# A change to a kernel

A Trainium2 kernel in raw Bass. Each change is traced through the code before it is run; then its result is given, and at the end why.

## The inputs

From the reference program:

~~~python
D_MODEL = 1024
BATCH = 1
SEQ = 256
DEPTH = 1
N_HEADS = 8
HEAD_DIM = 64
ATTN_WIDTH = N_HEADS * HEAD_DIM
IDX_HEADS = 8
IDX_DIM = 64
TOPK_MAX = 256
Q_BLOCK = 128
CONV_CH = 512
CONV_WIDTH = 31
D_FF = -(-8 * D_MODEL // (3 * 256)) * 256
N_MOD = 6
EPS = 1e-6
CHUNK = 64
N_MEM = 256
ROPE_THETA = 10000.0
NEG = -1e30
A_HEADS = 4
A_DK = 64
A_DV = 2 * A_DK
A_QK_W = A_HEADS * 2 * A_DK
A_WIDTH = A_HEADS * A_DV
B_HEADS = 8
B_DH = 64
B_WIDTH = B_HEADS * B_DH
B_LEFT_CHUNKS = 8
B_MAX_REL = 256
X_HEADS = 4
X_DH = D_MODEL // X_HEADS
D_FF_2 = -(-(8 * D_MODEL) // (3 * 256)) * 256
OFF_QA = 0
OFF_KA = OFF_QA + A_QK_W
OFF_VA = OFF_KA + A_QK_W
OFF_QB = OFF_VA + A_WIDTH
OFF_KB = OFF_QB + B_WIDTH
OFF_VB = OFF_KB + B_WIDTH
OFF_GA = OFF_VB + B_WIDTH
OFF_GB = OFF_GA + D_MODEL
IN_COLS = OFF_GB + D_MODEL
_drawn_inputs = setup_inputs
def setup_inputs(seed=0):
    out = dict(first_inputs(seed))
    for name, value in second_inputs(seed + 1).items():
        if name != "x":
            out[name + "_2"] = value
    return out
def setup_inputs(seed=0):
    import zlib
    import numpy as np
    out = dict(_drawn_inputs(seed))
    spreads = {}
    factors = {'norm_mix_g': 4.509,
     'b_dw': 6.16,
     'conv_ln_g': 8.0,
     'conv_ln_b': 8.0,
     'norm_ffn_g': 7.095,
     'lam_q1_2': 8.0,
     'lam_k1_2': 3.133,
     'rel_bias_2': 7.682,
     'norm_cross_g_2': 8.0,
     'norm_mem_g_2': 7.19,
     'lam_q2_2': 3.784,
     'lam_k2_2': 2.764,
     'norm_ffn_g_2': 8.0}
    for name, (base, spread) in spreads.items():
        noise = np.random.default_rng([zlib.crc32(name.encode()), seed]).standard_normal(out[name].shape)
        drawn = base * np.exp(spread * noise) if base else spread * noise
        out[name] = __import__('jax').numpy.asarray(drawn.astype(out[name].dtype))
    for name, factor in factors.items():
        out[name] = (out[name] * factor).astype(out[name].dtype)
    return out
~~~

## The kernel

This version passes the check below. Parts that the changes do not touch are left out, as marked.

~~~python
from contextlib import ExitStack
import concourse.bass as bass
from concourse import mybir
from concourse.alu_op_type import AluOpType as ALU
F32 = mybir.dt.float32
F32R = mybir.dt.float32r
ACT = mybir.ActivationFunctionType
AX_X = mybir.AxisListType.X
P = 128
SEQ = 256
TT = SEQ // P
D = 1024
# ... lines 13 to 19 left out
HEADS, DH = 8, 64
# ... lines 21 to 23 left out
CG = 4
# ... lines 25 to 33 left out
E_QA, E_KA, E_VA, E_QB, E_KB, E_VB, E_GA, E_GB = 0, 512, 1024, 1536, 2048, 2560, 3072, 4096
# ... lines 35 to 37 left out
IN2_COLS = (E_QB, E_KB, E_QA, E_KA, E_VB)
def constants(np):
    parts = {}
    i = np.arange(P)
    parts["ident"] = np.eye(P)
    parts["ones"] = np.ones((P, P))
    parts["half"] = np.full((P, KD), -0.5)
    parts["mean512"] = np.full((P, P), 1.0 / 512)
    rel = i[None, :] - i[:, None]
    parts["rel"] = np.concatenate([rel - P, rel], 1) * 8.0
    parts["causal"] = np.concatenate([np.zeros((P, P)), np.where(rel <= 0, 0.0, NEG)], 1)
    late = (i[None, :] // 64) > (i[:, None] // 64)
    parts["chunk"] = np.concatenate([np.zeros((P, P)), np.where(late, -8e30, 0.0)], 1)
# ... lines 51 to 55 left out
    at, n = {}, 0
    for name, a in parts.items():
        at[name] = (n, n + a.shape[1])
# ... lines 59 to 93 left out
    return max(q for q in range(p) if not native(q) and split_count(q) == split_count(p) - RING) + 1
N_H1, N_H2, N_FINAL1, N_M2, N_CR, N_F2, N_FINAL2 = range(7)
F_OF = {N_H1: 0, N_H2: 1, N_M2: 2, N_CR: 3, N_F2: 4}
V_MIX, V_FFN, V_MIX2, V_CROSS, V_MEM, V_FFN2, V_CLG, V_CLB, V_BDW, V_SUB, V_ADA = \
    0, 8, 16, 24, 32, 40, 48, 52, 56, 60, 61
V_ROWS = V_ADA + 48
FILL = (2,) + (1,) * 14 + (0,)
ADA_AT = (0, 1, 2, 7, 8, 9, 10, 11)
MIXED = (("h", E_VA), ("k", W), ("h", E_GA), ("h", E_GA + W), ("h", E_GB), ("h", E_GB + W), ("v", 0))
# ... lines 103 to 109 stand in the diff
LATE_TILES = {11: 1, 12: 1, 13: 1, 14: 1, 15: 3}
def filled(n, fill=FILL):
    return sum(fill[:max(n, 0)])
def build(nc, a, out):
    import numpy as np
    table, cols = constants(np)
    const_dram = nc.inline_tensor(table, name="shape_constants")
    cursor = [16512]
    def region(nbytes):
        at = cursor[0]
        cursor[0] += (nbytes + 31) // 32 * 32
        return at
    def sb(name, shape, dtype=F32, at=None):
        n = 4
        for s in shape[1:]:
            n *= s
        return nc.alloc_sbuf_tensor_at(name, shape, dtype, offset=region(n) if at is None else at)
# ... lines 127 to 132 left out
    z_at = region(2 * KF * SEQ * 4)
# ... lines 134 to 138 left out
    f_at = region(KD * SEQ * 4)
    f_h1 = sb("feature_rows_early", [P, KD, SEQ], at=f_at)
    mem_hi = sb("mem_hi", [P, KD, SEQ], F32R, at=f_at)
    m_at = region(KD * SEQ * 4)
    mem_lo = sb("mem_lo", [P, KD, SEQ], F32R, at=m_at)
    ada_start += [sb("ada_start4", [P, BLK], at=m_at), sb("ada_start5", [P, BLK], at=f_at)]
    g_at = region(2 * D * 4)
# ... lines 146 to 151 left out
    def C(name, lo=0, hi=None):
        c0, c1 = cols[name]
        return const[:, c0 + lo:(c1 if hi is None else c0 + hi)]
    ident, ones, mean512 = C("ident"), C("ones"), C("mean512")
# ... lines 156 to 163 left out
    wi_s = sb("index_weights", [P, TT, HEADS])
    lam = sb("lambda_parts", [P, 4, 64])
    kiT = sb("kiT", [P, SEQ])
    u_at = region(24576)
# ... lines 168 to 176 left out
    conv_in = sb("conv_in", [P, CG, PAD + SEQ], at=u_at + 14336)
    conv_out = sb("conv_out", [P, CG, SEQ], at=u_at + 14336 + 4576)
    conv_sq = sb("conv_sq", [P, CG, SEQ], at=u_at + 8192)
    qaT = sb("qaT", [P, CG, SEQ], at=u_at)
    kaT = sb("kaT", [P, CG, SEQ], at=u_at + 4096)
    qbT = sb("qbT", [P, CG, SEQ], at=u_at + 8192)
    kbT = sb("kbT", [P, CG, SEQ], at=u_at + 12288)
    rel_rows = sb("rel_bias_rows", [P, HEADS, SEQ], at=u_at + 16384)
    mem_rows = sb("mem_rows", [P, TT, D], at=u_at + 16384)
# ... lines 186 to 198 stand in the diff
    conv_lo = sb("conv_lo", [P, CG, SEQ], F32R, at=z_at + (IN1 + C_QI) * 4)
    ff_act = sb("silu_rows", [P, TT, GW], at=w_at)
    ff_hid = sb("hidden_rows", [P, TT, GW], at=w_at + 2048)
    tmp_rows = sb("tmp_rows", [P, TT, W], at=w_at + 4096)
    assert cursor[0] <= 229344, cursor[0]
    y_rows = z[:, :, C_V:C_V + W]
    y2_rows = z[:, :, W:2 * W]
    k_rows = mem_v = z[:, :, E_QB:E_QB + D]
    merged = z[:, :, 0:D]
    bank = [nc.alloc_psum_tensor(f"bank{i}", [P, W], F32) for i in range(8)]
# ... lines 209 to 231 left out
    sem = Named()
    FAMILIES = [("attention", ("a1_", "b_", "d_", "x_"),
                 {n: (16, 16, 8, 8) for n in ("scores", "turned", "pT", "pv")}
# ... lines 235 to 248 left out
    def after(tag, name, value):
        _, tags, counts = family(tag)
        base = sum(counts[name][:tags.index(tag)]) if name in counts else 0
        return event(tag, name), base + value
# ... lines 253 to 266 left out
        if n == 11:
            return ada_tail[:]
        if n == 10 or 16 <= n < 20:
            return ada_start[4 + n % 2][:]
        return ada_late[n % 2][:] if 12 <= n < 16 else ada_raw[:, n % 2, :]
    def ada_signal(n):
        return (ada_start_landed[n], 16) if n < 8 else (ada_landed[n % 2], 16 * ((n - 8) // 2 + 1))
    def pe_tiles(n):
# ... lines 275 to 281 stand in the diff
    @block.sync
    def _(sp):
        sp.dma_start(c_cols[:], a["c"].rearrange("o (k p) -> p (o k)", p=P), allow_slow_non_contiguous=True).then_inc(sem["c_landed"], 16)
        early = cols["half"][1]
        sp.dma_start(const[:, 0:early], const_dram[:, 0:early]).then_inc(sem["const_landed"], 16)
        rows = [("norm_mix_g", V_MIX, 8), ("norm_ffn_g", V_FFN, 8), ("norm_mix_g_2", V_MIX2, 8),
                ("norm_cross_g_2", V_CROSS, 8), ("norm_mem_g_2", V_MEM, 8), ("norm_ffn_g_2", V_FFN2, 8),
                ("conv_ln_g", V_CLG, 4), ("conv_ln_b", V_CLB, 4), ("b_dw", V_BDW, 4), ("subln_g_2", V_SUB, 1),
# ... lines 290 to 295 left out
        def load(b, src, wide=None, i=0, step=0):
# ... lines 297 to 305 left out
            elif wide == "pair":
# ... lines 307 to 338 left out
        def load_ff(b, win, wout):
            for j in range(2):
                load(b + j, pair_src(win, 4 * j, 0), "pair")
            with sp.Fori(0, 5) as i:
                for j in range(4):
                    load(b + 2 + j, pair_src(win, 4 * (j % 2), i * 2 + (1 + j // 2)), "pair", i, 8)
# ... lines 345 to 357 left out
        src = bass.AP(tensor=rb.tensor, offset=rb.offset + 1 + P, ap=[[1, P], [2 * SEQ + 1, HEADS], [1, SEQ]])
        sp.dma_start(rel_rows[:], src).then_inc(sem["rel_landed"], 16)
# ... lines 360 to 388 left out
    def _(pool):
# ... lines 390 to 405 left out
        def rstd(n):
            pool.wait_ge(nt["mean"], n + 1)
            pool.tensor_tensor(stat[:, 4:6], stat[:, 2:4], C("half", 0, 2), ALU.pow).then_inc(nt["rstd"], 1)
# ... lines 409 to 429 left out
        pool.tensor_tensor(stat[:, 62:64], stat[:, 60:62], C("half", 0, TT), ALU.pow).then_inc(sem["ln_rstd"], 1)
# ... lines 431 to 435 left out
        pool.tensor_tensor(stat[:, 52:54], stat[:, 50:52], C("half", 0, TT), ALU.pow).then_inc(sem["mem_rstd"], 1)
# ... lines 437 to 439 left out
        pool.tensor_tensor(stat[:, 24:32], stat[:, 16:24], C("half", 0, 8), ALU.pow).then_inc(sem["sub_rstd"], 1)
        rstd(N_CR)
        rstd(N_F2)
        for t in range(TT):
            pool.wait_ge(sem["final2_mean"], t + 1)
            pool.tensor_tensor(stat[:, 6 + t:7 + t], stat[:, 4 + t:5 + t], C("half", 0, 1), ALU.pow)\
                .then_inc(sem["final2_rstd"], 1)
    @block.tensor
    def _(pe):
# ... lines 449 to 453 left out
        def piece(p, u, j, n, i=0, kbase=0, norm=None, ready=None, hidden=None, pair=None, counted=True, free=None,
                  hi=a_hi, lo=a_lo, freed_by=None):
            if native(p):
                b, half = block_of(p)
# ... lines 458 to 469 left out
            for t in range(TT):
                if j == 0 and freed_by is not None:
                    pe.wait_ge(*freed_by)
                elif j == 0 and u >= 2 and hidden is None:
                    pe.wait_ge(acc_free[t], (u - (pair is None) if free is None else free) + i * 2)
                for kk in range(2):
                    kt = 2 * j + kk
                    ps = bank[2 * (u % 2 if pair is None else pair) + t][:]
                    if native(p):
                        w = raw[:, b % RAW, half * PIECE + kk * W:half * PIECE + (kk + 1) * W]
# ... lines 480 to 488 left out
        def turn(n, src):
            for g in range(4):
# ... lines 491 to 493 left out
                for kk in range(2):
                    kt = 2 * g + kk
                    for t in range(TT):
                        last = pe.transpose(bank[4 + g][:, kk * SEQ + t * P:kk * SEQ + (t + 1) * P],
                                            src[:, t, kt * P:(kt + 1) * P], ident)
                last.then_inc(nt["turned"], 1)
        def turn_x(ready, parts=((0, 0, KD), (1, 0, KD))):
            for t, k0, k1 in parts:
                pe.wait_ge(*ready(t, k1))
                for kt in range(k0, k1):
                    last = pe.transpose(bank[4 + kt // 2][:, (kt % 2) * SEQ + t * P:(kt % 2) * SEQ + (t + 1) * P],
                                        x[:, t, kt * P:(kt + 1) * P], ident)
                    if t == TT - 1 and kt % 2:
                        last.then_inc(nt["turned"], 1)
        def hold(n, b):
            for _ in range(n):
                pe.matmul(bank[b][:, 0:SEQ], ident, const[:, 0:SEQ], start=True, stop=True)
        def turn4(b0, src_cols, src, done, n=CG):
            for g in range((n + 1) // 2):
                for kk in range(min(2, n - 2 * g)):
                    c = src_cols + (2 * g + kk) * P
                    for t in range(TT):
                        last = pe.transpose(bank[b0 + g][:, kk * SEQ + t * P:kk * SEQ + (t + 1) * P],
                                            src[:, t, c:c + P], ident)
# ... lines 518 to 540 left out
        pe.transpose(bank[3][:, 0:V_ROWS], vec_rows[0:V_ROWS, :], ident[0:V_ROWS, 0:V_ROWS])
        for g in range(CG):
            last = pe.transpose(bank[3][:, P + g * TAPS:P + (g + 1) * TAPS], tap_rows[:, g * P:(g + 1) * P],
                                ident[0:TAPS, 0:TAPS])
# ... lines 545 to 582 left out
        LOGITS = [(t, h) for t in range(TT) for h in range(HEADS)]
        def logits(n0, n1):
            for n in range(n0, n1):
                t, h = LOGITS[n]
                keys = P * (t + 1)
                if n >= 2:
                    pe.wait_ge(sem["relu_done"], n - 1)
                half = slice(64 * (h % 2), 64 * (h % 2) + 64)
                pe.matmul(bank[4 + n % 2][:, 0:keys], qiT[half, h // 2, t * P:(t + 1) * P], kiT[half, 0:keys],
# ... lines 592 to 595 left out
        for s in range(1, 6):
            for j in range(4):
                piece(P_IN1 + 4 * s + j, U_IN1 + s, j, 4)
                if (s, j) == (1, 2):
                    for t in range(TT):
                        pe.wait_ge(acc_free[t], U_SMALL + 1)
                        last = pe.transpose(bank[4][:, t * HEADS:(t + 1) * HEADS], kiT[DH:SMALL, t * P:(t + 1) * P],
                                            ident[DH:SMALL, DH:SMALL])
# ... lines 604 to 628 left out
                elif (s, j) == (4, 1):
                    logits(11, 13)
                    evicted(3)
                    pe.wait_ge(sem["mod_copied"], 3)
                    turn4(6, C_Q, z, sem["q_turned"])
                    logits(13, 14)
                elif (s, j) == (4, 2):
                    logits(14, 16)
                elif (s, j) == (5, 0):
                    evicted(4)
                    pe.wait_ge(sem["q_moved"], 2)
                    turn4(6, C_K, z, sem["k_turned"])
        def attention(tag, q, k, v_cols, pv_banks, between, first):
            def scores(n):
# ... lines 643 to 651 stand in the diff
                pe.wait_ge(*after(tag, "exp", n + 1))
                if n >= 1:
                    pe.wait_ge(*after(tag, "pT", n))
                for kt in range(t + 1):
                    last = pe.transpose(bank[6][:, kt * P:(kt + 1) * P], p_work[:, n % 2, 0, kt * P:(kt + 1) * P], ident)
                last.then_inc(event(tag, "turned"), 1)
            def values(n):
                h, t = STEPS[n]
                pe.wait_ge(*after(tag, "pT", n + 1))
                for kt in range(t + 1):
                    last = pe.matmul(bank[pv_banks + t][:, h * DH:(h + 1) * DH], pT[:, n % 2, kt, :],
                                     z[:, kt, v_cols + h * DH:v_cols + (h + 1) * DH],
                                     start=(kt == 0), stop=(kt == t))
                last.then_inc(event(tag, "pv"), 1)
# ... lines 666 to 673 stand in the diff
            if tag == "a1_":
                hold(2, 7)
            values(len(STEPS) - 1)
        def gate_pieces(n):
            for j in range(max(filled(n), 2), filled(n + 1)):
                piece(P_IN1 + 24 + j, U_IN1 + 6 + j // 4, j % 4, 4, pair=1)
        def ln_mean():
            pe.wait_ge(sem["conv_done"], CG * TAPS)
            pe.wait_ge(sem["shapes_landed"], 16)
# ... lines 683 to 695 left out
        def last_modulation(scores):
            scores(0)
            scores(1)
            piece(P_IN1 + 24, U_IN1 + 6, 0, 4, pair=1, free=U_IN1 + 5)
            evicted(5)
            piece(P_IN1 + 25, U_IN1 + 6, 1, 4, pair=1)
# ... lines 702 to 704 left out
        attention("a1_", qT, kT, C_V, 0, gate_pieces, last_modulation)
# ... lines 706 to 708 left out
        def turn_merged(tag, half):
            pe.wait_ge(*after(tag, "merged", TT * (half + 1)))
            for g in (2 * half, 2 * half + 1):
                for kk in range(2):
                    kt = 2 * g + kk
                    for t in range(TT):
                        last = pe.transpose(bank[4 + g][:, kk * SEQ + t * P:kk * SEQ + (t + 1) * P],
                                            z[:, t, kt * P:(kt + 1) * P], ident)
# ... lines 717 to 722 left out
        pe.wait_ge(*after("a1_", "max", 16))
# ... lines 724 to 775 left out
        def feed_forward(p, u, norm, tag, gate_slot=None, last_one=False):
            def turn_hidden(s, wait, i=0):
                pe.wait_ge(*after(tag, "hidden", wait + i * 4))
                for kk in range(2):
                    for t in range(TT):
                        last = pe.transpose(bank[4 + s % 2][:, kk * SEQ + t * P:kk * SEQ + (t + 1) * P],
                                            ff_hid[:, t, kk * P:(kk + 1) * P], ident)
# ... lines 783 to 812 left out
            for kt in range(2, split):
                if kt == 5 and not last_one:
                    pe.wait_ge(*after(tag, "hidden_lo", NSLAB_FF))
                    pe.wait_ge(sem["mem_landed"], 16)
                    for g in range(4):
                        for kk in range(2):
                            c = 2 * g + kk
                            for t in range(TT):
                                last = pe.transpose(bank[4 + g][:, kk * SEQ + t * P:kk * SEQ + (t + 1) * P],
                                                    mem_rows[:, t, c * P:(c + 1) * P], ident)
# ... lines 823 to 851 left out
        for j in range(3):
            piece(P_IN2 + 8 + j, U_IN2 + 2, j, 4)
            if j == 0:
# ... lines 855 to 857 left out
                turn4(4, E_QB, z, sem["t2"])
                turn4(6, E_KB, z, sem["t2"])
        piece(P_IN2 + 11, U_IN2 + 2, 3, 4)
        slab(P_IN2 + 12, U_IN2 + 3)
        for j in range(3):
            piece(P_IN2 + 16 + j, U_IN2 + 4, j, 4)
            if j == 0:
                pe.wait_ge(sem["t2_copied_act"], 2)
                pe.wait_ge(sem["t2_copied_dve"], 2)
                pe.wait_ge(sem["rope_sum"], TT)
                turn4(6, E_QA, z, sem["t2"])
        def last_input_piece(scores):
            scores(0)
# ... lines 871 to 876 stand in the diff
                  free=U_IN2 + 4 if j < 4 else None)
        def mixed_step(n):
            for j in range(filled(n, FILL2), filled(n + 1, FILL2)):
                mixed_piece(j)
# ... lines 881 to 891 stand in the diff
        def d_scores(n):
            h, t = DS[n]
            keys = P * (t + 1)
            for c in range(2):
                m = 2 * n + c
                if m >= len(D_BANKS):
                    pe.wait_ge(*after("d_", "max", m - len(D_BANKS) + 1))
                half = slice(64 * c, 64 * c + 64)
                last = pe.matmul(bank[D_BANKS[m % len(D_BANKS)]][:, 0:keys], qaT[half, h, t * P:(t + 1) * P],
                                 kaT[half, h, 0:keys], start=True, stop=True)
            last.then_inc(event("d_", "scores"), 1)
        def d_turn(n):
# ... lines 904 to 907 left out
            for kt in range(t + 1):
                last = pe.transpose(bank[6][:, kt * P:(kt + 1) * P], p_work[:, n % 2, 0, kt * P:(kt + 1) * P], ident)
            last.then_inc(event("d_", "turned"), 1)
        def d_values(n):
            h, t = DS[n]
            pe.wait_ge(*after("d_", "pT", n + 1))
            for kt in range(t + 1):
                last = pe.matmul(bank[t][:, h * P:(h + 1) * P], pT[:, n % 2, kt, :],
                                 z[:, kt, E_VA + h * P:E_VA + (h + 1) * P], start=(kt == 0), stop=(kt == t))
# ... lines 917 to 923 stand in the diff
        for n in range(len(DS)):
            if n:
                mixed_step(16 + n)
            d_turn(n)
            if n + 2 < len(DS):
                d_scores(n + 2)
            if n == 1:
                pe.wait_ge(sem["yb"], TT)
# ... lines 932 to 946 left out
        def value_piece(j):
            piece(P_V1 + j + 4 * (j // 2), U_V1, j, 4, hi=mem_hi, lo=mem_lo, pair=0, free=U_OUT2 + 1)
        def turn_q(half, b):
            for g in range(2):
                for kk in range(2):
                    kt = 4 * half + 2 * g + kk
                    for t in range(TT):
                        last = pe.transpose(bank[b + g][:, kk * SEQ + t * P:kk * SEQ + (t + 1) * P],
                                            qx_rows[:, t, kt * P:(kt + 1) * P], ident)
# ... lines 956 to 958 left out
        for j in range(4):
            piece(P_CQ + j, U_CQ, j, 4, norm=N_CR, pair=1, free=U_OUT2 + 2)
# ... lines 961 to 968 left out
        def x_scores(n):
# ... lines 970 to 978 left out
            last.then_inc(event("x_", "scores"), 1)
        def x_turn(n):
# ... lines 981 to 983 left out
            for kt in range(TT):
                last = pe.transpose(bank[6 + n % 2][:, kt * P:(kt + 1) * P], p_work[:, n % 2, 0, kt * P:(kt + 1) * P], ident)
# ... lines 986 to 993 left out
        for j in range(4):
            piece(P_CQ1 + j, U_CQ1, j, 4, pair=1, free=U_CQ + 1)
# ... lines 996 to 1014 left out
    def _(act):
        def conv(p, n=1, i=0):
            for q in range(p, p + n):
                if native(q):
                    continue
                b, half = block_of(q)
# ... lines 1021 to 1027 left out
                act.activation(w_hi[:, slot, 0:m], raw[:, b % RAW, half * PIECE:half * PIECE + m], ACT.Copy)\
# ... lines 1029 to 1039 left out
        def rows1(n, src, dst):
            act.wait_ge(nt["rstd"], n + 1)
            act.wait_ge(nt["sumsq"], TT * (n + 1))
            act.activation(dst[:, 1, :], src[:, 1, :], ACT.Copy, scale=stat[:, 5:6]).then_inc(nt["rows1"], 1)
        def features(n, f, gain, shift, first=None):
# ... lines 1045 to 1052 left out
            def rounded(g):
                act.wait_ge(nt["feat_dve" if g % 2 else "feat_act"], 2 * fi + g // 2 + 1)
                act.activation(a_hi[:, 2 * g:2 * g + 2, :], f[:, 2 * g:2 * g + 2, :], ACT.Copy).then_inc(nt["hi"], 1)
# ... lines 1056 to 1058 left out
            for g in range(1, 4):
                rounded(g)
                if first is not None:
                    conv(first + g)
        def features_x(n, gain):
            fi = F_OF[n]
            for g in range(4):
                act.wait_ge(nt["turned"], 4 * fi + g + 1)
                for kk in range(2):
                    kt = 2 * g + kk
                    last = act.activation(a_hi[:, kt, :], bank[4 + g][:, kk * SEQ:(kk + 1) * SEQ], ACT.Copy,
                                          scale=gain[:, kt:kt + 1])
                last.then_inc(nt["hi"], 1)
        def copy_pair(done, n, dst, b, copied):
            act.wait_ge(done, n)
            act.activation(dst, two(b), ACT.Copy).then_inc(copied, 1)
# ... lines 1075 to 1082 left out
        def slab_out(p, u, c, func, i=0, pair=None, scaled=False):
            for t in range(TT):
# ... lines 1085 to 1088 left out
                act.activation(z[:, t, bass.ds(i * (2 * W) + c, W)] if not isinstance(i, int) else z[:, t, c:c + W],
                               bank[2 * (u % 2 if pair is None else pair) + t][:], func,
                               scale=stat[:, 4 + t:5 + t] if scaled else 1.0).then_inc(acc_free[t], 1)
        def softmax_exp(tag, n):
            h, t = STEPS[n]
            keys = P * (t + 1)
# ... lines 1095 to 1097 left out
            act.activation(p_work[:, n % 2, 0, 0:keys], s_work[:, n % 2, 0, 0:keys], ACT.Exp, scale=-1.0,
                           bias=stat[:, 32 + n % 2:33 + n % 2], accum_out=stat[:, 36 + t * 8 + h:37 + t * 8 + h])\
                .then_inc(event(tag, "exp"), 1)
        def project_slabs(p, u, n):
            for s in range(n):
                for k in range(4):
                    if s == 4 and k == 3:
                        softmax_exp("b_", 0)
                        softmax_exp("b_", 1)
                    if s == 4 and k == 1:
                        copy_pair(sem["t2"], 5, qaT[:, 0:2, :], 6, sem["t2_copied_act"])
                    conv(p + 4 * s + 4 + k)
                    if s == 1 and k < 2:
                        copy_pair(sem["key_turned"], k + 1, mem_kT[:, 2 * k:2 * k + 2, :], 4 + k, sem["key_copied"])
                    if s == 2 and k == 0:
                        copy_pair(sem["t2"], 1, qbT[:, 0:2, :], 4, sem["t2_copied_act"])
                        copy_pair(sem["t2"], 3, kbT[:, 0:2, :], 6, sem["t2_copied_act"])
# ... lines 1115 to 1117 left out
                act.activation(z[:, 0, IN2_COLS[s]:IN2_COLS[s] + W], bank[2 * ((u + s) % 2)][:], ACT.Copy,
                               scale=stat[:, 4:5]).then_inc(acc_free[0], 1)
        def relu(n0, n1):
            for n in range(n0, n1):
                keys = P * (n // HEADS + 1)
# ... lines 1123 to 1125 left out
                act.activation(relu_t[:, n % 2, 0:keys], bank[4 + n % 2][:, 0:keys], ACT.Relu, scale=DH ** -0.5)\
                    .then_inc(sem["relu_done"], 1)
        def both(done, dst, b, copied):
            for g in range(2):
                copy_pair(done, g + 1, dst[:, 2 * g:2 * g + 2, :], b + g, copied)
        conv(P_SMALL, 4)
        slab_out(P_FIRST + 3, U_FIRST, IN1_COLS[0], ACT.Copy)
        conv(P_SMALL + 4)
        for t in range(TT):
            act.wait_ge(piece_used, P_SMALL + 1)
            act.activation(kiT[0:SMALL, t * P:(t + 1) * P], bank[2 * (U_SMALL % 2)][0:SMALL, t * P:(t + 1) * P], ACT.Copy)\
                .then_inc(acc_free[t], 1)
        for s in range(1, 6):
            for k in range(4):
                conv(P_IN1 + 4 * s + 4 + k)
                if (s, k) == (2, 2):
                    act.wait_ge(sem["pad_zeroed"], 1)
                    for g in range(2):
                        copy_pair(sem["conv_turned"], g + 1, conv_in[:, 2 * g:2 * g + 2, PAD:], 6 + g, sem["conv_in"])
# ... lines 1145 to 1151 left out
                    relu(6, 8)
                elif (s, k) == (4, 0):
                    relu(8, 11)
                elif (s, k) == (4, 1):
                    relu(11, 13)
                    both(sem["q_turned"], qT, 6, sem["q_moved"])
                    relu(13, 14)
                elif (s, k) == (4, 2):
                    relu(14, 16)
                elif (s, k) == (5, 0):
                    both(sem["k_turned"], kT, 6, sem["k_moved"])
            slab_out(P_IN1 + 4 * s + 3, U_IN1 + s, IN1_COLS[s], ACT.Sigmoid if s == 1 else ACT.Copy)
        def softmax_steps(tag, between, weights, started):
            for n in range(started, 1):
                softmax_exp(tag, n)
            for n, (h, t) in enumerate(STEPS):
                between(n)
                if started <= n + 1 < len(STEPS):
                    softmax_exp(tag, n + 1)
                weights(n)
                act.wait_ge(*after(tag, "turned", n + 1))
                if n >= 2:
                    act.wait_ge(*after(tag, "pv", n - 1))
                act.activation(pT[:, n % 2, 0:t + 1, :], bank[6][:, 0:P * (t + 1)].rearrange("p (k n) -> p k n", k=t + 1),
                               ACT.Copy).then_inc(event(tag, "pT"), 1)
        def gate_out(n):
            for j in range(filled(n - 1), filled(n)):
                if j % 4 == 3:
                    slab_out(P_IN1 + 24 + j, U_IN1 + 6 + j // 4, IN1_COLS[6 + j // 4], ACT.Copy, pair=1)
        def gate_weights(n):
            conv(P_IN1 + 28 + filled(n - 1), FILL[n - 1] if n else 0)
        softmax_steps("a1_", gate_out, gate_weights, 0)
        gate_out(16)
        gate_weights(16)
        for g in range(2):
            act.wait_ge(sem["y1_turned"], g + 1)
            act.activation(a_hi[:, 2 * g:2 * g + 2, :], two(6 + g), ACT.Copy).then_inc(sem["y1_hi"], 1)
# ... lines 1189 to 1200 left out
        for g in range(CG):
            last = act.activation(conv_in[:, g, 0:SEQ], conv_out[:, g, :], ACT.Silu,
                                  scale=vt[:, V_CLG + g:V_CLG + g + 1], bias=vt[:, V_CLB + g:V_CLB + g + 1])
            if g % 2:
                last.then_inc(sem["swish"], 1)
                act.wait_ge(sem["swish"], g // 2 + 1)
                act.activation(conv_hi[:, g - 1:g + 1, :], conv_in[:, g - 1:g + 1, 0:SEQ], ACT.Copy)\
# ... lines 1208 to 1210 left out
        def merged_hi(tag, half):
            for g in (2 * half, 2 * half + 1):
                act.wait_ge(*after(tag, "merged_turned", g + 1))
                act.activation(a_hi[:, 2 * g:2 * g + 2, :], two(4 + g), ACT.Copy).then_inc(event(tag, "hi"), 1)
# ... lines 1215 to 1235 left out
        def feed_forward(p, u, tag, following, scaled=False):
# ... lines 1237 to 1242 left out
            def hidden_hi(s, dst, i=0):
                act.wait_ge(*after(tag, "hidden_turned", s + 1 + i * 2))
                act.activation(dst, two(4 + s % 2), ACT.Copy).then_inc(event(tag, "hidden_hi"), 1)
# ... lines 1246 to 1260 left out
            else:
                for k in range(16):
# ... lines 1263 to 1270 left out
                    elif 3 <= k < 7:
                        g = k - 3
                        act.wait_ge(sem["mem_turned"], g + 1)
                        for kt in (2 * g, 2 * g + 1):
                            last = act.activation(mem_hi[:, kt, :], bank[4 + g][:, (kt % 2) * SEQ:(kt % 2 + 1) * SEQ],
                                                  ACT.Copy, scale=vt[:, V_MEM + kt:V_MEM + kt + 1])
# ... lines 1277 to 1285 left out
        for t in range(TT):
            act.wait_ge(*((piece_used, P_K0 + 4) if t else (acc_done, U_K0 + 1)))
            act.activation(k0_rows[:, t, :], bank[2 * (U_K0 % 2) + t][:], ACT.Copy, scale=stat[:, 52 + t:53 + t])\
                .then_inc(acc_free[t], 1)
        conv(P_IN2 + 3)
        sumsq(N_M2, x, xs_u, lambda t: (sem["final1_done"], t + 1))
        act.wait_ge(nt["rstd"], N_M2 + 1)
        project_slabs(P_IN2, U_IN2, 5)
        def mixed_out(n):
            for j in range(filled(n - 1, FILL2), filled(n, FILL2)):
                if j % 4 == 3:
# ... lines 1297 to 1303 stand in the diff
            if kind == "k":
                act.wait_ge(sem["mem_rstd"], 1)
            for t in range(TT):
                if t == 0:
                    act.wait_ge(acc_done, U_IN2 + 5 + m + 1)
                else:
                    act.wait_ge(piece_used, P_IN2 + 20 + 4 * m + 4)
                scale = stat[:, 52 + t:53 + t] if kind in "kv" else stat[:, 4 + t:5 + t]
                act.activation(z[:, t, dst:dst + W], bank[2 + t][:], ACT.Copy, scale=scale).then_inc(acc_free[t], 1)
        def mixed_weights(n):
            conv(P_IN2 + 24 + filled(n, AHEAD2), AHEAD2[n])
        softmax_steps("b_", mixed_out, mixed_weights, 2)
        def d_exp(n):
            keys = P * (n % 2 + 1)
            act.wait_ge(*after("d_", "max", 2 * n + 2))
            if n >= 2:
                act.wait_ge(*after("d_", "turned", n - 1))
            for c in range(2):
                k = 2 * (n % 2) + c
                act.activation(p_work[:, n % 2, c, 0:keys], s_work[:, n % 2, c, 0:keys], ACT.Exp, scale=-1.0,
                               bias=d_stat[:, k:k + 1], accum_out=d_stat[:, 8 + k:9 + k]).then_inc(event("d_", "exp"), 1)
        mixed_out(16)
        d_exp(0)
        for n in range(8):
            keys = P * (n % 2 + 1)
            if n:
                mixed_out(16 + n)
            if n + 1 < 8:
                d_exp(n + 1)
            mixed_weights(16 + n)
# ... lines 1334 to 1336 left out
            act.activation(pT[:, n % 2, 0:n % 2 + 1, :], bank[6][:, 0:keys].rearrange("p (k n) -> p k n", k=n % 2 + 1),
                           ACT.Copy).then_inc(event("d_", "pT"), 1)
        mixed_out(24)
        conv(P_IN2 + 20 + AHEAD_PIECES, LOOP_PIECES + 4 - AHEAD_PIECES)
        for g in range(2):
            act.wait_ge(sem["y2_turned"], 1 + g)
            act.activation(a_hi[:, 2 * g:2 * g + 2, :], two(6 + g), ACT.Copy).then_inc(sem["y2_hi"], 1)
        def gate_sigmoid(c0, half=None):
            for c in (c0, c0 + W) if half is None else (c0 + half * W,):
# ... lines 1346 to 1357 left out
        for g in range(2):
            act.wait_ge(sem["ya_feat"], g + 1)
            act.activation(a_hi[:, 4 + 2 * g:6 + 2 * g, :], f_u[:, 2 * g:2 * g + 2, :], ACT.Copy).then_inc(sem["y2_hi"], 1)
# ... lines 1361 to 1372 left out
        def query_out(c):
            act.wait_ge(acc_done, (U_CQ1 if c else U_CQ) + 1)
            act.activation(qx_rows[:, 0, c * W:(c + 1) * W], bank[2][:], ACT.Copy, scale=stat[:, 4:5])\
# ... lines 1376 to 1378 left out
        copy_pair(sem["qx_turned"], 1, qxT[:, 0:2, :], 6, sem["qx_copied_act"])
        conv(P_CQ1 + 1, 2)
        act.wait_ge(acc_done, U_V1 + 1)
        act.activation(mem_v[:, 0, W:2 * W], bank[0][:], ACT.Copy, scale=stat[:, 52:53]).then_inc(acc_free[0], 1)
# ... lines 1383 to 1394 left out
        for n in range(8):
# ... lines 1396 to 1400 left out
            act.activation(pT[:, n % 2, :, :], bank[6 + n % 2][:, 0:SEQ].rearrange("p (k n) -> p k n", k=2), ACT.Copy)\
                .then_inc(event("x_", "pT"), 1)
            if n == 0:
                copy_pair(sem["qx_turned"], 3, qxT[:, 4:6, :], 0, sem["qx_copied_act"])
# ... lines 1405 to 1421 left out
    def _(dve):
        def conv(p, n=1, i=0):
            for q in range(p, p + n):
                if native(q):
                    continue
                b, half = block_of(q)
# ... lines 1428 to 1430 left out
                dve.tensor_tensor(w_lo[:, slot, 0:m], raw[:, b % RAW, half * PIECE:half * PIECE + m],
# ... lines 1432 to 1440 left out
        def features(n, f, gain, shift, first=None):
# ... lines 1442 to 1453 left out
            if first is not None:
                conv(first)
# ... lines 1456 to 1461 left out
            for g in range(1, 4):
                residue(g)
                if first is not None:
                    conv(first + g)
# ... lines 1466 to 1479 left out
        def copy_pair(done, n, dst, b, copied):
            dve.wait_ge(done, n)
            dve.tensor_copy(dst, two(b)).then_inc(copied, 1)
# ... lines 1483 to 1516 left out
        def rope(i, op):
            c, t = (E_QA, E_KA)[i // 2], i % 2
            heads = z[:, t, c:c + W].rearrange("p (h d) -> p h d", d=DH)
            turned = z[:, t, E_GA:E_GA + W].rearrange("p (h d) -> p h d", d=DH)
            if op == 0:
                sn_lo = C("sin", t * DH, t * DH + 32).unsqueeze(1).to_broadcast([P, 8, 32])
                sn_hi = C("sin", t * DH + 32, (t + 1) * DH).unsqueeze(1).to_broadcast([P, 8, 32])
# ... lines 1524 to 1528 left out
            elif op == 1:
                cs = C("cos", t * DH, (t + 1) * DH).unsqueeze(1).to_broadcast([P, 8, DH])
# ... lines 1531 to 1538 left out
                dve.tensor_tensor_reduce(tmp_rows[:, 0, c * DH:(c + 1) * DH], lam[:, 2 * c, :], lam[:, 2 * c + 1, :],
                                         1.0, 0.0, ALU.mult, ALU.add, stat[:, 54 + c:55 + c]).then_inc(sem["lam_dots"], 1)
        def lambda_sum():
            dve.wait_ge(sem["lam_exp"], 1)
            dve.scalar_tensor_tensor(out=stat[:, 58:59], in0=stat[:, 56:57], scalar=0.8 - 0.6, in1=stat[:, 57:58],
                                     op0=ALU.add, op1=ALU.subtract).then_inc(sem["lambda"], 1)
        def band_step(n):
            h, t = STEPS[n]
            keys = P * (t + 1)
# ... lines 1548 to 1562 stand in the diff
            for s in range(n):
                for k in range(4):
                    conv(p + 4 * s + 4 + k)
                    if s == 4 and k == 2:
                        band_step(0)
                        band_step(1)
                    if s == 2 and k == 0:
                        copy_pair(sem["t2"], 2, qbT[:, 2:4, :], 5, sem["t2_copied_dve"])
                        copy_pair(sem["t2"], 4, kbT[:, 2:4, :], 7, sem["t2_copied_dve"])
# ... lines 1572 to 1575 left out
                    if s == 4 and k == 1:
                        copy_pair(sem["t2"], 6, qaT[:, 2:4, :], 7, sem["t2_copied_dve"])
# ... lines 1578 to 1593 left out
        def index_scores(n0, n1):
            dve.wait_ge(sem["shapes_landed"], 16)
            for n in range(n0, n1):
                t, h = n // HEADS, n % HEADS
                keys = P * (t + 1)
# ... lines 1599 to 1601 left out
                add = C("causal", SEQ - keys) if h == 0 else score[:, t, 0:keys]
                dve.scalar_tensor_tensor(out=score[:, t, 0:keys], in0=relu_t[:, n % 2, 0:keys], scalar=wi_s[:, t, h:h + 1],
# ... lines 1604 to 1617 left out
        def top_rounds(t, rounds, taps_between):
            row = score[:, t, 0:P * (t + 1)]
            dve.wait_ge(sem["score_step"], HEADS * (t + 1))
# ... lines 1621 to 1630 left out
        def top_mask(t):
            keys = P * (t + 1)
            row = score[:, t, 0:keys]
# ... lines 1634 to 1638 left out
            dve.tensor_tensor(row, row, C("causal", SEQ - keys), ALU.add).then_inc(sem["top_step"], 1)
            top_steps[0] += 2
        conv(P_SMALL)
        for s in range(2):
            for k in range(4):
                ada_ops(2 * k, 4 + s, ada_acc[:, s, :])
                conv(P_IN1 + 4 * s + 4 + k)
                if (s, k) == (1, 3):
                    dve.wait_ge(sem["wi_turned"], 1)
                    dve.tensor_scalar(wi_s[:], bank[4][:, 0:TT * HEADS].rearrange("p (t h) -> p t h", t=TT), HEADS ** -0.5,
# ... lines 1649 to 1689 left out
                elif (s, k) == (5, 0):
                    top_rounds(1, range(0, 2), 1)
                elif (s, k) == (5, 1):
                    top_rounds(1, range(2, 5), 1)
                elif (s, k) == (5, 2):
                    top_rounds(1, range(5, 7), 1)
                elif (s, k) == (5, 3):
                    top_rounds(1, range(7, 8), 1)
                    top_mask(1)
# ... lines 1699 to 1707 stand in the diff
            for m in range(late_done[0], late_done[0] + n):
                slab = 8 + m // 8
                if m == 8:
                    dve.wait_ge(*after("a1_", "exp", 16))
                ada_ops(m % 8, slab, ada_acc[:, LATE_SLOT[slab - 6], :], m % 8 + 1)
            late_done[0] += n
        dve.wait_ge(sem["top_step"], top_steps[0])
        selected_bias(0)
        for n, (h, t) in enumerate(STEPS):
            keys = P * (t + 1)
            dve.wait_ge(*after("a1_", "scores", n + 1))
# ... lines 1719 to 1725 stand in the diff
            conv_taps(min(here, 1))
            if n + 1 < len(STEPS):
                selected_bias(n + 1)
            conv_taps(max(here - 1, 0))
            if n in LATE_TILES:
                late_products(LATE_TILES[n])
            for m in range(n - 1, n if n < len(STEPS) - 1 else n + 1):
                if m >= 1:
# ... lines 1734 to 1751 left out
        head_outputs("a1_", 16, HEADS, lambda t: [t], y_rows, sem["y1"])
# ... lines 1753 to 1777 left out
        def merged_lo(tag, half):
            for g in (2 * half, 2 * half + 1):
# ... lines 1780 to 1816 left out
        for r in range(TT):
            last = dve.tensor_scalar(conv_sq[:, 0, r * P:(r + 1) * P], ident, stat[:, 62 + r:63 + r], None, ALU.mult)
# ... lines 1819 to 1856 left out
        def feed_forward(p, u, tag, gate, ada=None, scaled=False, last_one=False):
# ... lines 1858 to 1886 left out
            else:
                for k in range(16):
                    conv(p + 6 + k)
                    if k in ADA_AT:
                        m = ADA_AT.index(k)
# ... lines 1892 to 1934 left out
        def mixed_weights(n):
            conv(P_IN2 + 24 + filled(n, AHEAD2), AHEAD2[n])
        for n in range(len(STEPS)):
            if n >= 2:
                band_step(n)
            if n:
                mixed_weights(n - 1)
        mixed_weights(15)
        dve.wait_ge(sem["lambda"], 1)
        def d_max(n):
            par = n % 2
            keys = P * (par + 1)
            dve.wait_ge(*after("d_", "scores", n + 1))
            if n >= 2:
                dve.wait_ge(*after("d_", "exp", 2 * (n - 1)))
            for c in range(2):
                dve.tensor_tensor_reduce(s_work[:, par, c, 0:keys], bank[D_BANKS[(2 * n + c) % len(D_BANKS)]][:, 0:keys],
                                         C("chunk", SEQ - keys), -DH ** -0.5, 3e38, ALU.add, ALU.min,
# ... lines 1953 to 1969 left out
        head_outputs("b_", 16, HEADS, lambda t: [t], y2_rows, sem["yb"])
        d_mix(0)
        d_max(1)
        for n in range(8):
            if n:
                d_mix(n)
            mixed_weights(16 + n)
# ... lines 1977 to 2029 left out
        for g in (2, 3):
            copy_pair(sem["key_turned"], g + 1, mem_kT[:, 2 * g:2 * g + 2, :], 2 + g, sem["key_copied"])
        conv(P_CQ1)
        copy_pair(sem["qx_turned"], 2, qxT[:, 2:4, :], 7, sem["qx_copied_dve"])
# ... lines 2034 to 2048 left out
        for n in range(8):
            dve.wait_ge(*after("x_", "scores", n + 1))
# ... lines 2051 to 2059 left out
            elif n == 2:
                copy_pair(sem["qx_turned"], 4, qxT[:, 6:8, :], 1, sem["qx_copied_dve"])
# ... lines 2062 to 2092 left out
~~~

## The check

Each version is built for the chip and then run in the instruction-level simulator with its race detector on. The run must end, and the outputs must be finite and agree with the reference within bounds. A version can fail by a data race, a semaphore race, a deadlock, NaN or inf, wrong values, a read of memory that it has not written, or a refusal by the build. The simulator fills memory that was never written with NaN and refuses most reads of bytes that still belong to an earlier tile. The race detector takes semaphore waits and drains, with what follows from them, as order. Queue order serves between TensorE's matmuls and transposes, except in the row-tile case below; on another engine it does not order a compute instruction's write after an earlier compute instruction's read, whatever the distance. It also counts as data races, when nothing orders them, two engines on one PSUM bank and 32-partition quadrant, reads included; two matmuls from different row tiles of one tiling mode into one bank and quadrant; and two Pool instructions in which different Q7 cores both read or both write the same 16 partitions, the cores being counted from each operand's start partition. A wait on an engine's compute instruction covers its earlier compute instructions. Most reads of SBUF or PSUM bytes last written under another tensor's name are refused, padding included.

## Change 1, to the kernel above

~~~diff
--- before.py
+++ after.py
@@ -103,7 +103,7 @@
 FILL2 = (1,) * 24
 AHEAD2 = (0,) * 2 + (1,) * 22
 ROPE = (((0, 0), (0, 1)), ((0, 2), (1, 0)), ((1, 1), (1, 2)))
-TURN_AT = (1, 2)
+TURN_AT = (1, 2, 3, 4)
 LOOP_PIECES = sum(FILL2)
 AHEAD_PIECES = 4 + sum(AHEAD2)
 A1_TAPS = (1,) + (9,) * 10 + (7,)
@@ -186,13 +186,13 @@
     k0_rows = sb("key_rows_first", [P, TT, W], at=u_at + 8192)
     qxT = sb("qxT", [P, KD, SEQ], at=u_at)
     qx_rows = sb("qx_rows", [P, TT, D], at=u_at + 8192)
-    w_at = region(13 * 1024)
+    w_at = region(14 * 1024)
     ada_acc = sb("ada_acc", [P, 6, W], at=w_at)
     score = sb("score", [P, TT, SEQ], at=z_at + TT * IN1 * 4)
     s_work = sb("masked_scores", [P, 2, 2, SEQ], at=w_at + 2048)
     p_work = sb("probabilities", [P, 2, 2, SEQ], at=w_at + 6144)
     pT = sb("probabilities_T", [P, 2, TT, P], at=w_at + 10240)
-    bias_t = sb("bias_tile", [P, SEQ], at=w_at + 12288)
+    bias_t = sb("bias_tile", [P, 2, SEQ], at=w_at + 12288)
     relu_t = sb("relu_tile", [P, 2, SEQ], at=w_at + 6144)
     ada_late = [sb(f"ada_late{t}", [P, BLK], at=z_at + (t * IN1 + C_GA) * 4) for t in range(TT)]
     conv_hi = sb("conv_hi", [P, CG, SEQ], F32R, at=z_at + C_QI * 4)
@@ -275,7 +275,10 @@
         return (1, 1, 1, 1, 0, 0, 0, 1)[n]
     def ada_count(slab):
         return 8 * slab - sum(pe_tiles(n) for n in range(min(2 * slab, 8)))
-    STEPS = [(h, t) for h in range(HEADS) for t in range(TT)]
+    STEPS = [(2 * pair + e, t) for pair in range(HEADS // 2) for t in range(TT) for e in range(2)]
+    SCORE_BANKS = (4, 5, 7)
+    def score_bank(n):
+        return bank[SCORE_BANKS[n % len(SCORE_BANKS)]]
     block = nc.Block()
     ctx = ExitStack()
     ctx.enter_context(block)
@@ -643,9 +646,9 @@
                 h, t = STEPS[n]
                 keys = P * (t + 1)
                 half = slice(64 * (h % 2), 64 * (h % 2) + 64)
-                if n >= 2:
-                    pe.wait_ge(*after(tag, "max", n - 1))
-                pe.matmul(bank[4 + n % 2][:, 0:keys], q[half, h // 2, t * P:(t + 1) * P], k[half, h // 2, 0:keys],
+                if n >= 3:
+                    pe.wait_ge(*after(tag, "max", n - 2))
+                pe.matmul(score_bank(n)[:, 0:keys], q[half, h // 2, t * P:(t + 1) * P], k[half, h // 2, 0:keys],
                           start=True, stop=True).then_inc(event(tag, "scores"), 1)
             def turn_p(n):
                 h, t = STEPS[n]
@@ -666,8 +669,9 @@
             first(scores)
             for n in range(len(STEPS)):
                 turn_p(n)
-                if n + 2 < len(STEPS):
+                if n % 2 == 0 and n + 2 < len(STEPS):
                     scores(n + 2)
+                    scores(n + 3)
                 between(n)
                 if n >= 1:
                     values(n - 1)
@@ -871,6 +875,7 @@
             scores(1)
             piece(P_IN2 + 19, U_IN2 + 4, 3, 4)
             pe.wait_ge(sem["t2_copied_act"], 3)
+            pe.wait_ge(sem["t2_copied_dve"], 3)
         def mixed_piece(j):
             hi, lo = (a_hi, a_lo) if MIXED[j // 4][0] == "h" else (mem_hi, mem_lo)
             piece(P_IN2 + 20 + j, U_IN2 + 5 + j // 4, j % 4, 4, pair=1, hi=hi, lo=lo,
@@ -881,11 +886,10 @@
             if n in TURN_AT:
                 g = TURN_AT.index(n)
                 pe.wait_ge(sem["rope_sum"], 2 * TT)
-                pe.wait_ge(*((sem["t2_copied_act"], 4) if g else (sem["t2_copied_dve"], 3)))
-                for kk in range(2):
-                    c = E_KA + (2 * g + kk) * P
-                    for t in range(TT):
-                        last = pe.transpose(bank[7][:, kk * SEQ + t * P:kk * SEQ + (t + 1) * P], z[:, t, c:c + P], ident)
+                pe.wait_ge(sem["t2_copied_act"], 3 + g)
+                for t in range(TT):
+                    last = pe.transpose(bank[6][:, SEQ + t * P:SEQ + (t + 1) * P],
+                                        z[:, t, E_KA + g * P:E_KA + (g + 1) * P], ident)
                 last.then_inc(sem["t2"], 1)
         attention("b_", qbT, kbT, E_VB, 0, mixed_step, last_input_piece)
         DS = [(h, t) for h in range(4) for t in range(TT)]
@@ -917,7 +921,7 @@
             last.then_inc(event("d_", "pv"), 1)
         pe.wait_ge(*after("b_", "max", 16))
         pe.wait_ge(*after("b_", "pT", 16))
-        pe.wait_ge(sem["t2_copied_act"], 5)
+        pe.wait_ge(sem["t2_copied_act"], 7)
         d_scores(0)
         mixed_step(16)
         d_scores(1)
@@ -1297,7 +1301,8 @@
                     mixed_slab_out(j // 4)
             if n - 1 in TURN_AT:
                 g = TURN_AT.index(n - 1)
-                copy_pair(sem["t2"], 7 + g, kaT[:, 2 * g:2 * g + 2, :], 7, sem["t2_copied_act"])
+                act.wait_ge(sem["t2"], 7 + g)
+                act.activation(kaT[:, g, :], bank[6][:, SEQ:2 * SEQ], ACT.Copy).then_inc(sem["t2_copied_act"], 1)
         def mixed_slab_out(m):
             kind, c = MIXED[m]
             dst = c if kind == "h" else E_QB + c
@@ -1548,15 +1553,15 @@
             if n == 0:
                 dve.wait_ge(sem["rel_landed"], 16)
             if t == 0:
-                if n:
-                    dve.wait_ge(*after("b_", "max", n))
-                dve.scalar_tensor_tensor(out=bias_t[:], in0=rel_rows[:, h, ::-1], scalar=8.0, in1=C("chunk"),
+                if n >= 2:
+                    dve.wait_ge(*after("b_", "max", n - 1))
+                dve.scalar_tensor_tensor(out=bias_t[:, h % 2, :], in0=rel_rows[:, h, ::-1], scalar=8.0, in1=C("chunk"),
                                          op0=ALU.mult, op1=ALU.add).then_inc(event("b_", "bias"), 1)
                 dve.wait_ge(*after("b_", "bias", h + 1))
             dve.wait_ge(*after("b_", "scores", n + 1))
             if n >= 2:
                 dve.wait_ge(*after("b_", "exp", n - 1))
-            dve.tensor_tensor_reduce(s_work[:, n % 2, 0, 0:keys], bank[4 + n % 2][:, 0:keys], bias_t[:, SEQ - keys:],
+            dve.tensor_tensor_reduce(s_work[:, n % 2, 0, 0:keys], score_bank(n)[:, 0:keys], bias_t[:, h % 2, SEQ - keys:],
                                      -DH ** -0.5, 3e38, ALU.add, ALU.min, stat[:, 32 + n % 2:33 + n % 2])\
                 .then_inc(event("b_", "max"), 1)
         def project_slabs(p, u, n):
@@ -1699,9 +1704,9 @@
         def selected_bias(n):
             h, t = STEPS[n]
             keys = P * (t + 1)
-            if n:
-                dve.wait_ge(*after("a1_", "max", n))
-            dve.scalar_tensor_tensor(out=bias_t[:, 0:keys], in0=C("rel", SEQ - keys), scalar=2.0 ** -(h + 1),
+            if n >= 2:
+                dve.wait_ge(*after("a1_", "max", n - 1))
+            dve.scalar_tensor_tensor(out=bias_t[:, n % 2, 0:keys], in0=C("rel", SEQ - keys), scalar=2.0 ** -(h + 1),
                                      in1=score[:, t, 0:keys], op0=ALU.mult, op1=ALU.add).then_inc(event("a1_", "bias"), 1)
         late_done = [0]
         def late_products(n):
@@ -1719,7 +1724,7 @@
             dve.wait_ge(*after("a1_", "bias", n + 1))
             if n >= 2:
                 dve.wait_ge(*after("a1_", "exp", n - 1))
-            dve.tensor_tensor_reduce(s_work[:, n % 2, 0, 0:keys], bank[4 + n % 2][:, 0:keys], bias_t[:, 0:keys],
+            dve.tensor_tensor_reduce(s_work[:, n % 2, 0, 0:keys], score_bank(n)[:, 0:keys], bias_t[:, n % 2, 0:keys],
                                      -DH ** -0.5, 3e38, ALU.add, ALU.min, stat[:, 32 + n % 2:33 + n % 2])\
                 .then_inc(event("a1_", "max"), 1)
             here = A1_TAPS[n] if n < len(A1_TAPS) else 0
~~~

### Trace

1. Hunks in diff order.
 - `TURN_AT` grows from two entries to (1, 2, 3, 4).
 - `w_at` grows from 13 KiB to 14 KiB, and `bias_t` becomes [P, 2, SEQ].
 - `STEPS` becomes pair-major: (0,0),(1,0),(0,1),(1,1),(2,0)... `score_bank(n)` rotates over banks 4, 5, 7.
 - `scores(n)` waits on max n-2 and uses `score_bank`.
 - The attention loop issues two scores on even n.
 - `last_input_piece` adds a wait on `t2_copied_dve` 3.
 - `mixed_step` turns E_KA one column group per step into bank 6, columns 256 to 511, instead of two groups into bank 7.
 - The wait before `d_scores(0)` rises to `t2_copied_act` 7.
 - ACT copies kaT one group at a time out of bank 6.
 - `band_step` uses bias slot h%2, and `selected_bias` and the a1 max use slot n%2.

2. `w_at` and `bias_t`. The size is 2*256*4 = 2048 bytes from 12288, so it ends at 14336 = 14*1024. It fits its region, and pT ends at 10240+2048 = 12288. The full cursor total depends on left-out lines and growth is 1 KiB, so no sum is formed.

3. `STEPS`. Does any per-step column depend on the old order? The exp sum goes to `36 + t * 8 + h`, and pv goes to bank t, columns h*64. Both are indexed by (h, t), so the order is free. Each pv group runs kt=0..t without interruption, so one group's start flag cannot clear an open group in that bank. The DVE lines 1734 to 1751 are left out and are not judged.

4. Score banks. Steps 0, 1, 2, 3 use banks 4, 5, 7, 4. Step 0 (head 0) is on rows 0-63 and step 3 (head 1) on rows 64-127, both in bank 4. Can these two row tiles meet? `pe.wait_ge(*after(tag, "max", n - 2))` at n=3 asks for max 1, which is step 0's reduction, itself behind scores 1. They are ordered. Step 15 (bank 4) waits for max 13, which is step 12, the bank's previous user. The neighbours scores(n+2) and scores(n+3) always land in different banks.

5. Issue order. The first call gives scores 0 and 1, n=0 gives 2 and 3, n=2 gives 4 and 5, and n=12 gives 14 and 15. At n=14 the bound stops it. All 16 are issued. ACT's exp(n+1) needs max n+2, whose scores were issued no later than PE iteration n-1. No cycle appears.

6. Bank 7 in a1. Step 14 uses bank 7, and `hold(2, 7)` writes it after the loop. `turn_p(15)` waited for exp 16. The exp's own max wait falls in lines 1095 to 1097, but exp reads s_work and the stat column which that max produces. PE's `pe.wait_ge(*after("a1_", "max", 16))` comes only later. With the max wait in those left-out lines the hold is ordered; nothing printed contradicts it. Scores(2) follows the ACT copy of kT out of bank 7, whose wait is also in left-out lines.

7. Bias slots. In a1, slot n%2 was last read at step n-2, which is max count n-1, and that is the wait. In b_, n=4 writes slot 0 (h=2), last read at step 2, count 3 = n-1. At n=5 slot 1 was last read at step 3, count 4 = n-1. The bias events count in head order 1..8, matching `h + 1`. Steps 2 and 3 read slots 0 and 1, already waited on at steps 0 and 1. The second slot is written before each read with the same or wider keys.

8. `t2_copied` counts. Printed ACT copies are qbT, kbT and qaT, making 3. The four kaT copies bring 4 to 7, and `mixed_step` waits 3+g = 3, 4, 5, 6. PE increments t2 to 7, 8, 9, 10, matching `7 + g`. DVE's copies of qbT, kbT and qaT make 3, the last issued at s=4, k=1 before `band_step(0)`, so the new wait is reachable. It also orders scores(2) in bank 7 after DVE's qaT read of bank 7.

9. kaT turn in bank 6. PE at n=1 runs `turn_p(1)` into bank 6 columns 0:128 and increments "turned" to 2. Being odd, it issues no scores. It then runs `mixed_step(1)`: piece 1, and transposes into `bank[6][:, SEQ + t * P:SEQ + (t + 1) * P]`. ACT, once turned reaches 2, runs `act.activation(pT[:, n % 2, 0:t + 1, :], bank[6][:, 0:P * (t + 1)]...)` for step 1, reading the same bank on all four quadrants. Does PE wait for pT 2 before the new transposes?

10. The waits inside the turn are `rope_sum` 2*TT and `t2_copied_act` 3+g = 3. The third `t2_copied_act` is qaT's copy in `project_slabs`, long before pT(1). The `rope_sum` producer is on left-out lines, but reaching its count is independent of ACT's pT(1) as far as the printed code goes. `turn_p(1)` itself waited only for exp 2 and pT 1, which is step 0.

11. Could piece 1 (P_IN2+21) supply the order through left-out waits? ACT's conversions up to P_IN2+23 are issued in `project_slabs(P_IN2, U_IN2, 5)`, whose last conv is p+16+4+3. AHEAD2 is 0 at steps 0 and 1, so nothing the piece consumes from ACT lies after pT(1). Its bank release is `free=U_IN2 + 4`, from a slab evicted before `softmax_steps`. `values(0)`, which comes after the turn, waits only pT 1; the first wait on pT 2 is in `turn_p(2)`. So the PE write and the ACT read are unordered.

12. Disjoint columns do not rescue this. The Trainium skill's PSUM page says collisions go by bank and 32-partition quadrant, disjoint columns included, with wrong reads the usual result. The check counts the pair as a data race.

13. The reverse direction. At ACT step 2, `mixed_out(2)` waits t2 7 and reads `bank[6][:, SEQ:2 * SEQ]`. PE's `turn_p(2)` writes bank 6 after exp 3 and pT 2. ACT issues exp(2) and pT(1) in its iteration 1, both before this copy, so neither covers it. A second unordered pair exists, repeating for the other turns. In the old code the turn used bank 7, which no score or pT used during b_; moving it beside pT made the conflict.

14. Weighing. Scores, bias slots, counts and issue order hold on the printed lines. The bank 6 sharing in `mixed_step` lacks an order in both directions, from n=1 on, on every schedule. No deadlock or build refusal is seen ahead of it. The forecast is a PSUM bank conflict between the TensorE kaT transposes and ScalarE's pT or kaT reads of bank 6.

Verdict before the run: it fails with a data race (chance of passing: 5 in 100).

### Result

The version failed with a data race.

~~~text
PsumBankConflict: PSUM bank conflict (core 0): Activation READ(bank6) and the earlier PE WRITE(bank6) both use PSUM bank 6, partitions 0-31, and nothing orders them: the earlier instruction is PE instruction #2107 and engine Activation is only synchronized with PE instructions through #2093.
Prior Instruction I-2736 :  PE Matmult out=[dt.float32@bank6_set+384:[[512, 128], [1, 128]]] in=[dt.float32@constants_73_set:[[1416, 128], [1, 128]], dt.float32@z_projected_55_set+5704:[[10384, 128], [1, 128]]] start_tensor_calc=True stop_tensor_calc=True is_transpose=True tile_size=(128, 128) tile_position=(0, 0)  update:S[t2]++1
Current Instruction I-5306 : ACT Activation wait:S[attention_turned]>=18 out=[dt.float32@probabilities_T_110_set+256:[[512, 128], [1, 128]]] in=[dt.float32@bank6_set:[[512, 128], [1, 128]], 0, 1, 0] func=ActivationFunctionType.Copy  update:S[attention_pT]++1
~~~

## Trying a fix

Steps 9 to 11 found this: PE #2107, `mixed_step(1)`'s second transpose into bank 6 from column 384, is unordered with ACT's step-1 `pT` read (`attention_turned` 18 is 16+2). The repair needs step 13's reverse order too: `pT` before the turn, kaT copy before the next `turn_p`.

~~~diff
--- before.py
+++ after.py
@@ -669,4 +669,6 @@
             first(scores)
             for n in range(len(STEPS)):
+                if tag == "b_" and n - 1 in TURN_AT:
+                    pe.wait_ge(sem["t2_copied_act"], 4 + TURN_AT.index(n - 1))
                 turn_p(n)
                 if n % 2 == 0 and n + 2 < len(STEPS):
@@ -887,4 +889,5 @@
                 g = TURN_AT.index(n)
                 pe.wait_ge(sem["rope_sum"], 2 * TT)
+                pe.wait_ge(*after("b_", "pT", n + 1))
                 pe.wait_ge(sem["t2_copied_act"], 3 + g)
                 for t in range(TT):
~~~

Bank 6 now alternates: `turn_p(n)`, ACT's `pT` n+1, the kaT turn, its copy raising `t2_copied_act` to 4+g, then `turn_p(n+1)`. No cycle shows: `pT(n)` needs `pv` n-1, issued in PE iteration n-1, and the copy needs only `t2` 7+g. Mixed piece n is issued before the new wait. The main risk is a hidden second fault, such as step order in the left-out DVE lines after `late_products`, or the unprinted `D_BANKS`. Chance of passing: 82 in 100.

The patched version passed the check.

The run confirms the two waits together; it tested neither alone, and the patched version was not run on a chip. The patch cures the fault and keeps the whole change. It gives up the overlap of the key turn and `values(n - 1)` with that step's `pT` read. The old `3 + g` wait is now redundant. "the copy needs only `t2` 7+g" omits queue order: at n=4 the copy follows `mixed_slab_out(0)`.

## Why change 1 failed

The deciding rule, stated by the check and the message, is that two engines on one PSUM bank and quadrant need an order, reads included.

Before the change the keys were turned in bank 7, which the scores (4 and 5) and pT (6) did not use.

A chip would be harmed if the accesses overlap: the PSUM page reports `PSUM_COLLISION` and mostly wrong reads even at disjoint columns. The failed version was not run on a chip.

The trace in hindsight. The forecast was right. Steps 9 to 12 decided it, and they hold. Step 13's second pair, the kaT copy against `turn_p(2)`, is not in the message, and no run tested it alone; the patched version orders it with the `t2_copied_act` wait before `turn_p(n)`. Step 6 rested on left-out lines (the exp's max wait), as did step 3 for the DVE output lines and steps 10 and 11 for the `rope_sum` producer and the piece's own waits. The message settles the doubt in steps 10 and 11: nothing there ordered the pair.

To carry over. When a change puts accesses of two engines into one PSUM bank and 32-partition quadrant, check that each access of one engine is ordered, one way or the other, against each of the other's, reads included, even where the columns are disjoint.
